# A change to a kernel

A Trainium2 kernel in raw Bass. Each change is traced through the code before it is run; then its result is given, and at the end why.

## The inputs

From the reference program:

~~~python
D_MODEL = 1024
BATCH = 1
SEQ = 256
DEPTH = 1
NSA_WIDTH = D_MODEL // 2
POOL_WIDTH = D_MODEL // 4
SGU_WIDTH = D_MODEL // 4
MIX_WIDTH = NSA_WIDTH + POOL_WIDTH + SGU_WIDTH
NSA_HEADS = 8
NSA_KV_GROUPS = 2
HEADS_PER_GROUP = NSA_HEADS // NSA_KV_GROUPS
HEAD_DIM = NSA_WIDTH // NSA_HEADS
KV_WIDTH = NSA_KV_GROUPS * HEAD_DIM
GATE_WIDTH = NSA_HEADS * 3
CMP_STRIDE = 16
CMP_LEN = 2 * CMP_STRIDE
CMP_HIDDEN = 2 * HEAD_DIM
SEL_BLOCK = 64
SEL_TOPK = 16
N_LOCAL_SEL = 2
SEL_RATIO = SEL_BLOCK // CMP_STRIDE
SEL_AGG = (1.0, 2.0, 2.0, 2.0, 1.0)
FORCE_SCORE = 1e9
WINDOW = 512
Q_BLOCK = 128
REL_BUCKETS = 32
REL_MAX_DIST = 1024
POOL_WINDOWS = (2, 4, 8, 16)
POOL_GROUPS = len(POOL_WINDOWS)
POOL_CH = POOL_WIDTH // POOL_GROUPS
SGU_GROUPS = 4
SGU_CH = SGU_WIDTH // SGU_GROUPS
SGU_CHUNK = 128
IN_WIDTHS = (NSA_WIDTH, KV_WIDTH, KV_WIDTH, KV_WIDTH, KV_WIDTH, KV_WIDTH, KV_WIDTH,
             GATE_WIDTH, POOL_WIDTH, SGU_WIDTH, SGU_WIDTH)
MEM_LEN = 256
def setup_inputs(seed=0):
    out = dict(first_inputs(seed))
    for name, value in second_inputs(seed + 1).items():
        if name != "x":
            out[name + "_2"] = value
    return out
def setup_inputs(seed=0):
    import zlib
    import numpy as np
    out = dict(_drawn_inputs(seed))
    spreads = {}
    factors = {'cmp_b1': 8.0,
     'cmp_b2': 8.0,
     'sgu_norm_b': 8.0,
     'conv_b': 6.864,
     'mlstm_head_norm_w_2': 7.432}
    for name, (base, spread) in spreads.items():
        noise = np.random.default_rng([zlib.crc32(name.encode()), seed]).standard_normal(out[name].shape)
        drawn = base * np.exp(spread * noise) if base else spread * noise
        out[name] = __import__('jax').numpy.asarray(drawn.astype(out[name].dtype))
    for name, factor in factors.items():
        out[name] = (out[name] * factor).astype(out[name].dtype)
    return out
~~~

## The kernel

This version passes the check below. Parts that the changes do not touch are left out, as marked.

~~~python
from contextlib import ExitStack
import concourse.bass as bass
from concourse import mybir
F32 = mybir.dt.float32
F32R = mybir.dt.float32r
ALU = mybir.AluOpType
ACT = mybir.ActivationFunctionType
AX = mybir.AxisListType
P = 128
S = 256
META = 16
T = META + S
D = 1024
KT = D // P
HEADS, GROUPS, HD = 8, 2, 64
# ... lines 16 to 22 left out
LHEADS = 4
EPS = 1e-6
MASKED = -1.0e30
STRIPS = 4
STRIP = P // STRIPS
EDGE, PITCH, FRAME = 48, 320, 64
# ... lines 29 to 41 left out
TILE = {}
_t = 0
for _name, _n in _LAYOUT:
    TILE[_name] = _t
# ... lines 46 to 64 left out
ACT_LSTM = ACT_CONV + E_TILES
SQ_H1, SQ_FINAL = 32, 40
EARLY = 3
WARM, WARM_SPREAD = 2, 2
# ... lines 69 to 76 stand in the diff
    return slice(k * w, (k + 1) * w) if isinstance(k, int) else bass.ds(k * w, w)
class Chain:
    def __init__(self, eng, sem):
        self.eng, self.sem, self.count = eng, sem, 0
# ... lines 81 to 86 left out
    def note(self, ins):
        ins.then_inc(self.sem, 1)
        self.count += 1
        return ins
    def wait(self):
        self.eng.wait_ge(self.sem, self.count + self.earlier)
    def link(self, ins):
        self.note(ins)
        self.wait()
def build(nc, weights, x_in, mem_in, meta_in, params, final_gain, rel_bias, onehot, out, bias_rows):
    with ExitStack() as ctx:
        def sb(name, shape, dt=F32):
            return ctx.enter_context(nc.sbuf_tensor(name, shape, dt))
        def sem(name):
            return ctx.enter_context(nc.semaphore(name))
        def psum(name, cols):
            return ctx.enter_context(nc.psum_tensor(name, [P, cols], F32))
# ... lines 104 to 116 left out
        ident = sb("ident", [P, P])
# ... lines 118 to 126 left out
        small = sb("small", [P, 160])
# ... lines 128 to 130 left out
        def ar(off, *dims):
            n = 1
            for d in dims:
                n *= d
            v = AR[:, off:off + n]
            if len(dims) == 1:
                return v
            if len(dims) == 2:
                return v.rearrange("p (a b) -> p a b", a=dims[0])
            if len(dims) == 3:
                return v.rearrange("p (a b c) -> p a b c", a=dims[0], b=dims[1])
            return v.rearrange("p (a b c d) -> p a b c d", a=dims[0], b=dims[1], c=dims[2])
        bias = ar(0, HEADS, S)
# ... lines 144 to 178 left out
        squares = [ar(at, 512) for at in (3072, 4608, 5120, 5632)]
# ... lines 180 to 204 left out
        lk = yv.rearrange("p (a b) -> p a b", a=KT)
        lq = sqv[:, 0:2048].rearrange("p (a b) -> p a b", a=KT)
        def heads_of(part):
            flat = part[:, :, :].rearrange("p a b -> p (a b)") if len(part.shape) == 3 else part
# ... lines 209 to 218 stand in the diff
        G = ar(7192, 2, 512)
        PF = ar(8216, L_PARTS)
# ... lines 221 to 227 stand in the diff
        gF = ar(6960, T)
        gA = ar(7232, T)
        gM = ar(7504, T)
        gone = ar(7776, T)
        lf = ar(8048, T)
        negM = ar(8448, T)[0:LHEADS, :]
        negFM = rstd_m[0:LHEADS, :]
        rstd_tok = small[:, 62:64]
        token_root = small[:, 60:62]
        acol = small[:, 0:12].rearrange("p (a b) -> p a b", a=3)
# ... lines 238 to 244 stand in the diff
        SC = psum("scores", 1024)
        PTB = psum("turned", 1024)
        OB = [psum("outs0", 512), psum("outs1", 512)]
        def spread(w):
# ... lines 249 to 288 left out
            sem("scores"), sem("max_ready"), sem("exped"), sem("probs"), sem("turned"), sem("copied"), sem("outs"))
        m_scores, m_max, m_exped, m_probs, m_turned, m_copied, m_outs = (
            sem("m_scores"), sem("m_max"), sem("m_exped"), sem("m_probs"), sem("m_turned"), sem("m_copied"), sem("m_outs"))
        f_init, f_gelu = sem("f_init"), sem("f_gelu")
        c_sig = sem("c_sig")
        g_raw, g_ln, g_rows, g_turned, g_cols = (
            sem("g_raw"), sem("g_ln"), sem("g_rows"), sem("g_turned"), sem("g_cols"))
        g_split, em_ready = sem("g_split"), sem("em_ready")
        l_vturned, l_vhi, l_vcopied = sem("l_vturned"), sem("l_vhi"), sem("l_vcopied")
        l_scores, l_decay, l_masked, l_weighted, l_phi, l_probs, l_num = (
            sem("l_scores"), sem("l_decay"), sem("l_masked"), sem("l_weighted"), sem("l_phi"), sem("l_probs"), sem("l_num"))
        l_den, l_squared, l_mean, l_root, l_scaled = (
            sem("l_den"), sem("l_squared"), sem("l_mean"), sem("l_root"), sem("l_scaled"))
        z_sig, z_freed, l_gated, l_turned = sem("z_sig"), sem("z_freed"), sem("l_gated"), sem("l_turned")
        rows_half, rows_squared, rows_based, rows_root, rows_rstd, rows_left, rows_right, rows_turned = (
# ... lines 304 to 309 left out
        def acc(t):
            return ACC[t % 2]
        def wide_acc(name, r, w):
            return acc(TILE[name] + r)[:, 0:w] if r < 2 else SC[:, (r - 2) * 512:(r - 2) * 512 + w]
        def pool_part(r, j):
            rows = slice(r * HD, (r + 1) * HD)
            return rows, acc(TILE["pool_mix"] + r)[rows, j * S:(j + 1) * S]
        def out_acc(m):
            return (SC[:, 0:S], SC[:, 512:512 + S], OB[0][:, 0:S])[m] if m < EARLY else acc(TILE["w_out"] + m)[:, 0:S]
# ... lines 319 to 324 left out
        def wait_evacuated(eng, t, i=0):
            eng.wait_ge(evacuated[t % 2], t // 2 + 1 + 2 * i)
# ... lines 327 to 333 left out
        def tile_cols(k, w):
            at = EDGE + k * (S if w == S else PITCH)
# ... lines 336 to 358 left out
        block = ctx.enter_context(nc.Block())
# ... lines 360 to 397 left out
        def _(pool):
            chain = Chain(pool, pool_steps)
            def sum_squares(ready, lo):
                ready(0)
                for m in range(1, KT - 1):
                    ready(m)
                    ins = nc.gpsimd.tensor_tensor(SS[:, lo:T], SQ[:, 0, lo:T] if m == 1 else SS[:, lo:T], SQ[:, m, lo:T], ALU.add)
# ... lines 405 to 407 left out
            def rest(pre, lo, h, l):
                for k in range(1, KT, 2):
                    pool.wait_ge(normed_hi, 8 * pre + k + 1)
                    nc.gpsimd.tensor_tensor(l(k), SQ[:, k, lo:T], h(k).bitcast(F32), ALU.subtract).then_inc(rest_pool, 1)
# ... lines 412 to 416 left out
            nc.gpsimd.affine_select(out=pick[:, :], in_=pick[:, :], compare_op=ALU.not_equal, fill=1.0, base=0,
                                    pattern=[[-STRIP, STRIPS]], channel_multiplier=1).then_inc(consts_ready, 1)
            nc.gpsimd.affine_select(out=ident[:, :], in_=ident[:, :], compare_op=ALU.not_equal, fill=1.0, base=0,
                                    pattern=[[-1, P]], channel_multiplier=1).then_inc(consts_ready, 1)
            chain.link(nc.gpsimd.affine_select(out=sel[:, :, :], in_=sel[:, :, :], compare_op=ALU.not_equal, fill=1.0, base=0,
                                               pattern=[[-1, LHEADS], [0, P]], channel_multiplier=1))
            nc.gpsimd.affine_select(out=sel[:, :, :], in_=sel[:, :, :], compare_op=ALU.not_equal, fill=1.0, base=-STRIP,
                                    pattern=[[-1, LHEADS], [0, P]], channel_multiplier=1).then_inc(consts_ready, 1)
# ... lines 425 to 429 left out
            nc.gpsimd.memset(Sc[:, 0, :, CMP_FIRST:NCMP], MASKED).then_inc(sc_masked, 1)
            pool.wait_ge(late_loaded, 16)
            sw = col("sgu_w", 0, 512).rearrange("p (h t) -> p h t", h=4)
            nc.gpsimd.affine_select(out=sw, in_=sw, compare_op=ALU.is_ge, fill=0.0, base=0,
                                    pattern=[[0, 4], [1, P]], channel_multiplier=-1).then_inc(sgu_masked, 1)
# ... lines 435 to 439 left out
            for j, done in enumerate((CHUNK["qa"], CHUNK["cmp"] + 1, CHUNK["cmp"] + 3, CHUNK["qb"])):
                wait_chunk(pool, done)
                pool.dma_start(bias[:, 2 * j:2 * j + 2, :],
# ... lines 443 to 447 left out
            def ffn_pool(p, i, hidden, rest):
# ... lines 449 to 452 left out
                nc.gpsimd.tensor_tensor(rest, Ft[:, p % 2, :], hidden.bitcast(F32), ALU.subtract).then_inc(act_lo, 1)
            with pool.Fori(0, 8) as i:
                for p in (0, 1):
# ... lines 456 to 471 stand in the diff
        def _(act):
            chain = Chain(act, act_steps)
            def hi(n, i=0):
# ... lines 475 to 477 left out
                nc.scalar.activation(w_hi[:, n % SLOTS, :], raw[:, n % SLOTS, :], ACT.Copy).then_inc(hi_ready, 1)
# ... lines 479 to 481 left out
            def load_root():
                nc.scalar.activation(small[:, 157:158], eps_col, ACT.Sqrt)
            def take_token_root(e):
                act.wait_ge(stat_ready, e + 1)
                nc.scalar.activation(token_root, OB[1][:, 0:2], ACT.Sqrt, bias=eps_col).then_inc(root_ready, 1)
            def take_root(e, w, loaded=False, stat=OB[1]):
# ... lines 488 to 490 left out
                nc.scalar.activation(root[:, 0:w // STRIPS], stat[:, 0:w // STRIPS], ACT.Sqrt, bias=eps_col).then_inc(root_ready, 1)
            def keep_rstd(e, w):
                act.wait_ge(rstd_spread, e + 1)
                nc.scalar.activation(rstd[:, T - w:T], spread(w), ACT.Copy).then_inc(rstd_ready, 1)
            def to_hi(pre, lo, dst, k):
                act.wait_ge(normed, k + 1)
                nc.scalar.activation(dst(k), SQ[:, k, lo:T], ACT.Copy).then_inc(normed_hi, 1)
            def to_hi_and_square(lo, u, gain, fill=None):
                for k in range(0, KT, 2):
                    for j in (k, k + 1):
                        act.wait_ge(x_updated, KT * u + j + 1)
                        nc.scalar.activation(XH[:, j, X_EDGE:X_EDGE + T - lo], XR[:, j, lo:T], ACT.Copy, scale=col(gain, j)).then_inc(raw_hi, 1)
# ... lines 503 to 505 left out
            def to_y(t, m, gain, n, src=None):
# ... lines 507 to 513 left out
                else:
                    wait_chunk(act, n)
                    nc.scalar.activation(Y[:, m, META:T], src, ACT.Copy, scale=col(gain, m)).then_inc(y_ready, 1)
# ... lines 517 to 549 left out
            for k in range(KT):
                if k % 4 == 0:
                    act.wait_ge(x_loaded[k // 4], 16)
                nc.scalar.activation(XH[:, k, X_EDGE:X_EDGE + T - META], XR[:, k, META:T], ACT.Copy, scale=col("g_mix_pre", k)).then_inc(normed_hi, 1)
# ... lines 554 to 563 left out
            nc.scalar.activation(rstd_tok, OB[0][:, S:S + 2], ACT.Copy).then_inc(token_rstd, 1)
            def shift(v, name):
                wait_evacuated(act, TILE[name])
                for g in range(GROUPS):
                    nc.scalar.activation(KC2[HD:P, v, g, 0:S - 1], KC2[0:HD, v, g, 1:S], ACT.Copy).then_inc(shifted, 1)
# ... lines 569 to 572 left out
            nc.scalar.activation(AH[:, 2048:3072], RF[:, :, :, :, :].rearrange("p a b c d -> p (a b c d)"), ACT.Copy).then_inc(rf_hi, 1)
# ... lines 574 to 577 left out
            nc.scalar.activation(vec[0:HEADS, :], PTB[0:HEADS, 512:1024], ACT.Copy).then_inc(bias_copied, 1)
            hi(9)
            def swap(j, name):
                wait_evacuated(act, TILE[name])
                for a, b in ((0, HD), (HD, 0)):
                    nc.scalar.activation(kS[a:a + HD, j, :], kT[b:b + HD, j, :], ACT.Copy).then_inc(swapped, 1)
# ... lines 584 to 593 left out
            nc.scalar.activation(rstd_m[:, 0:S], spread_mem(), ACT.Copy).then_inc(mem_rstd, 1)
            act.wait_ge(cmp_hidden, 1)
            nc.scalar.activation(hk, OB[1][:, 0:32], ACT.Gelu_apprx_tanh, bias=col("cmp_b1", 0)).then_inc(cmp_copied, 1)
            act.wait_ge(hc_zero, 1)
            for r in range(4):
                nc.scalar.activation(hc[:, :, r, 0:NCMP], OB[0][:, 0:32].rearrange("p (g c) -> p g c", g=2)[:, :, 0:NCMP],
                                     ACT.Gelu_apprx_tanh, bias=col("cmp_b1", 1)).then_inc(cmp_copied, 1)
# ... lines 601 to 673 left out
            for r in range(2):
                for j in range(2):
                    rows, mixed = pool_part(r, j)
# ... lines 677 to 712 left out
            def m_copy(h):
# ... lines 714 to 716 left out
                nc.scalar.activation(PTm[:, h % 2, :, :], PTB[:, (h % 2) * 512:(h % 2) * 512 + 512].rearrange("p (m t) -> p m t", m=2),
                                     ACT.Copy).then_inc(m_copied, 1)
            def m_hi(h):
                act.wait_ge(m_outs, h + 1)
                nc.scalar.activation(AH[:, EDGE + 2 * h * S:EDGE + (2 * h + 2) * S], OB[h % 2][:, :], ACT.Copy).then_inc(act_hi, 1)
# ... lines 722 to 766 left out
            def ffn_hidden(p, i, dst):
                act.wait_ge(act_ready, p + 1 + 2 * i)
                nc.scalar.activation(dst, Ft[:, p % 2, :], ACT.Copy).then_inc(act_hi, 1)
# ... lines 770 to 789 left out
            def conv_act(i, order=range(4)):
# ... lines 791 to 799 left out
                nc.scalar.activation(a_hi(i, T), Fc, ACT.Copy).then_inc(act_hi, 1)
# ... lines 801 to 804 left out
            for m in range(KT):
# ... lines 806 to 809 left out
                nc.scalar.activation(XH[:, m, X_EDGE:X_EDGE + T], XR[:, m, :], ACT.Copy, scale=col("g_mlstm", m)).then_inc(raw_hi, 1)
# ... lines 811 to 815 left out
            for m in range(KT):
                ahead(CHUNK["lk"] + m)
                to_hi(PRE_H1, 0, l_in(AH, 0), m)
            for m in range(KT):
                ahead(CHUNK["lq"] + m)
                if m == 0:
                    wait_evacuated(act, TILE["lgates"])
                    nc.scalar.activation(gx[0:36, :], gx[0:36, :], ACT.Identity, bias=col("gate_b")[0:36]).then_inc(g_raw, 1)
                    act.wait_ge(g_raw, 1)
                    chain.link(nc.scalar.activation(ge[32:36, :], gx[32:36, :], ACT.Abs))
                    chain.link(nc.scalar.activation(ge[32:36, :], ge[32:36, :], ACT.Exp, scale=-1.0))
                    nc.scalar.activation(gl[32:36, :], ge[32:36, :], ACT.Ln, bias=ones_1[32:36, 0:1]).then_inc(g_ln, 1)
            def decay(h):
                act.wait_ge(l_scores, h + 1)
                if h == 0:
                    act.wait_ge(g_cols, 1)
                    nc.scalar.activation(em, em, ACT.Exp).then_inc(em_ready, 1)
# ... lines 833 to 863 stand in the diff
                    v_hi(m - 2)
                if m == 6:
                    decay(0)
# ... lines 867 to 876 left out
            def l_hi(h):
                for v in range(4):
                    act.wait_ge(l_turned, 2 * h + v // 2 + 1)
                    nc.scalar.activation(l_out(AH, 4 * h + v), SC[:, v * S:(v + 1) * S], ACT.Copy,
                                         scale=col("head_norm", 4 * h + v)).then_inc(act_hi, 1)
            for h in range(LHEADS):
# ... lines 883 to 898 left out
                nc.scalar.activation(lroot, msq, ACT.Sqrt, bias=eps_col, scale=1.0 / 512).then_inc(l_root, 1)
# ... lines 900 to 928 left out
            for b in range(2):
# ... lines 930 to 934 left out
                nc.scalar.activation(final[:, b, 0:512], scaled[:, b, :], ACT.Copy, scale=small[:, 48 + b:49 + b]).then_inc(final_ready[b], 1)
        @block.tensor
        def _(pe):
# ... lines 938 to 1030 left out
            def side_by_side(count, n, t, o, xh, xl, u):
                for c in range(count):
                    begin(n + c, t + c, True, depth=2 if c < 2 else 4)
                for first in range(0, KT, 2):
                    for k in (first, first + 1):
                        cols = slice(k * P, (k + 1) * P)
# ... lines 1037 to 1041 left out
                    for k in (first, first + 1):
                        cols = slice(k * P, (k + 1) * P)
# ... lines 1044 to 1073 left out
            def pair_tokens(n, t, xh, xl, between=None, second=None, bank=None, depth=2, high=False):
# ... lines 1075 to 1082 left out
                for b in range(2):
# ... lines 1084 to 1086 left out
                    for k in range(KT):
                        if between and b == 0 and k == KT // 2:
                            between()
                        cols = slice(k * P, (k + 1) * P)
# ... lines 1091 to 1133 left out
            for c in range(2):
# ... lines 1135 to 1137 left out
                for k in range(KT):
                    j, cols = KT * c + k, slice(k * P, (k + 1) * P)
                    rows = slice(2048 + 64 * j, 2048 + 64 * (j + 1))
# ... lines 1141 to 1198 left out
            def qk(h):
# ... lines 1200 to 1208 left out
                for b in range(2):
                    for c in range(2):
                        rows = slice(c * HD, (c + 1) * HD)
# ... lines 1212 to 1382 left out
            stat_sum(NORM_H1, 2, lambda: pe.wait_ge(sq_ready, SQ_H1 + KT), T)
            for m in range(KT):
                chunk(CHUNK["lk"] + m, TILE["lk"] + m, xha, xla, T, between=(lambda: spread_rstd(NORM_H1, T)) if m == 0 else None)
            for m in range(KT):
                chunk(CHUNK["lq"] + m, TILE["lq"] + m, l_in(AH, META), l_in(AL, META), S, ready=h1_ready if m == 0 else None)
                if m == 6:
# ... lines 1389 to 1397 stand in the diff
            def l_qk(h):
                if h == 0:
                    pe.wait_ge(g_split, 1)
                    wait_evacuated(pe, TILE["lk"] + 7)
                    wait_evacuated(pe, TILE["lq"] + 7)
                elif h >= 2:
# ... lines 1404 to 1416 stand in the diff
                pe.wait_ge(l_probs, 2 * h + 2)
                for q in (1, 0):
                    if h:
                        if q:
                            pe.wait_ge(l_scaled, 4 * h)
# ... lines 1422 to 1428 stand in the diff
                        products += [(hi, VHI[b][:, h, :]), (hi, VLO[b][:, h, :]), (lo, VHI[b][:, h, :])]
                    for i, (p, v) in enumerate(products):
                        for half in range(2):
                            v_part = v[:, 0:258] if half == 0 else v[:, 258:L_COLS]
                            last = nc.tensor.matmul(num_acc(q, half), p, v_part, start=(i == 0), stop=(i == len(products) - 1))
                    last.then_inc(l_num, 1)
            def l_turn(h):
                for v in range(4):
                    for q in range(2):
                        if v == 0:
                            pe.wait_ge(l_gated, 2 * h + q + 1)
                        last = nc.tensor.transpose(SC[:, v * S + q * P:v * S + (q + 1) * P], G[:, q, v * P:(v + 1) * P], ident[:, :])
                    if v % 2:
                        last.then_inc(l_turned, 1)
            def v_turn(m):
                wait_evacuated(pe, TILE["lv"] + m)
                if m >= 2:
                    pe.wait_ge(l_vcopied, m - 1)
                if m == 0:
# ... lines 1448 to 1455 stand in the diff
                    v_turn(m - 1)
                if m == 4:
                    l_qk(0)
# ... lines 1459 to 1467 left out
            for h in range(LHEADS):
                n, t = CHUNK["oz"] + 8 * h, TILE["oz"] + 2 * h
                o = [acc(t)[:, :], acc(t + 1)[:, :]]
                for c in range(4):
# ... lines 1472 to 1480 left out
                    if c == 2 and h + 1 < LHEADS:
# ... lines 1482 to 1512 left out
        def _(dve):
            chain = Chain(dve, vec_steps)
            V = nc.vector
            def lo(n, i=0):
                dve.wait_ge(hi_ready, n + 1 + 4 * i)
                s = n % SLOTS
                V.tensor_tensor(w_lo[:, s, :], raw[:, s, :], w_hi[:, s, :].bitcast(F32), ALU.subtract).then_inc(lo_ready, 1)
# ... lines 1520 to 1527 left out
            def apply_norm(pre, gain, a, r, h, l, k):
# ... lines 1529 to 1532 left out
                if k >= 0 and (pre == PRE_X or k % 2 == 0):
                    dve.wait_ge(normed_hi, 8 * pre + k + 1)
                    V.tensor_tensor(l(k), SQ[:, k, a:T], h(k).bitcast(F32), ALU.subtract).then_inc(normed_lo, 1)
            def raw_rest(u, gain, a, k):
                dve.wait_ge(raw_hi, 8 * u + k + 1)
                V.scalar_tensor_tensor(out=XL[:, k, X_EDGE:X_EDGE + T - a], in0=XR[:, k, a:T], scalar=col(gain, k),
                                       in1=XH[:, k, X_EDGE:X_EDGE + T - a].bitcast(F32), op0=ALU.mult, op1=ALU.subtract).then_inc(raw_lo, 1)
            def post_norm(e, update, gain, a, first=None, between=None):
# ... lines 1541 to 1550 left out
                def add(k, scaled, n=2):
                    dve.wait_ge(vec_steps, scaled)
                    V.tensor_tensor(XR[:, k:k + n, META:T], XR[:, k:k + n, META:T], Y[:, k:k + n, META:T], ALU.add).then_inc(x_updated, n)
# ... lines 1554 to 1571 left out
            def rows_ahead(name, u, per):
                for c in range(2 * per):
                    ahead(CHUNK[name] + c)
                    if c == per + 1:
                        dve.wait_ge(rows_squared, 2 * u + 2)
                        V.tensor_scalar(row_base, row_sq, 1.0 / D, EPS, ALU.mult, ALU.add).then_inc(rows_based, 1)
            def rows_update(name, u, update, post, pre, a):
                t = TILE[name]
                for b in range(2):
# ... lines 1581 to 1586 left out
                    V.tensor_scalar(y_rows[:, b, 512:1024], SC[:, span(b, 512)], rstd_b, None, ALU.mult).then_inc(rows_right, 1)
                def add(k):
# ... lines 1589 to 1612 left out
            for v, name in enumerate(("kc", "vc")):
                n, t = CHUNK[name], TILE[name]
                wait_chunk(dve, n)
                for g in range(GROUPS):
                    rows = slice(g * HD, (g + 1) * HD)
# ... lines 1618 to 1686 left out
            for g in range(GROUPS):
                rows = slice(g * HD, (g + 1) * HD)
# ... lines 1689 to 1845 left out
            for r in range(2):
                dve.wait_ge(mix_hi, 4 + 2 * r)
                for j in range(2):
                    rows, mixed = pool_part(r, j)
# ... lines 1850 to 1922 left out
            def ffn_taps(p, v, i):
# ... lines 1924 to 1927 left out
                V.scalar_tensor_tensor(out=dst[:, 2:S], in0=Ut[:, v, 0:S - 2], scalar=taps[:, span(p + 2 * i, 1), 4 * v],
                                       in1=dst[:, 2:S], op0=ALU.mult, op1=ALU.add).then_inc(u_tapped, 1)
# ... lines 1930 to 1951 left out
            def conv_dve(i, first=False, second=False):
# ... lines 1953 to 1966 left out
                V.scalar_tensor_tensor(out=Yc, in0=CX[:, 0:T], scalar=ctaps[:, span(i, 1), 0], in1=Yc, op0=ALU.mult, op1=ALU.add).then_inc(c_conv, 1)
# ... lines 1968 to 1981 left out
                V.tensor_tensor(a_lo(i, T), Fc, a_hi(i, T).bitcast(F32), ALU.subtract).then_inc(act_lo, 1)
# ... lines 1983 to 1990 left out
            for m in range(KT):
# ... lines 1992 to 1994 left out
                freed(V.tensor_tensor(XR[:, m, :], acc(t)[:, 0:T], XR[:, m, :], ALU.add), t)
# ... lines 1996 to 1999 left out
            def lk_tiles(first, end):
                for m in range(first, end):
                    n, t = CHUNK["lk"] + m, TILE["lk"] + m
                    wait_chunk(dve, n)
                    freed(V.tensor_tensor(lk[:, m, :], acc(t)[:, 0:T], rstd[:, :], ALU.mult), t)
# ... lines 2005 to 2008 left out
            freed(V.tensor_tensor(gx[0:36, :], acc(t)[0:36, 0:T], rstd[0:36, :], ALU.mult), t)
# ... lines 2010 to 2012 left out
            for m in range(KT):
                n, t = CHUNK["lq"] + m, TILE["lq"] + m
                wait_chunk(dve, n)
                freed(V.tensor_scalar(lq[:, m, :], acc(t)[:, 0:S], S ** -0.5, None, ALU.mult), t)
                ahead(n)
# ... lines 2018 to 2028 stand in the diff
                    chain.note(V.tensor_scalar(lf[32:36, :], gx[32:36, :], 0.0, None, ALU.min))
                    chain.wait()
                    dve.wait_ge(g_ln, 1)
                    chain.link(V.tensor_tensor(lf[0:LHEADS, :], lf[32:36, :], gl[32:36, :], ALU.subtract))
                if m == 3:
                    chain.link(V.tensor_tensor_scan(gF[0:LHEADS, :], gone[0:LHEADS, :], lf[0:LHEADS, :], 0.0, ALU.mult, ALU.add))
                    V.tensor_tensor(gA[0:LHEADS, :], gx[0:LHEADS, :], gF[0:LHEADS, :], ALU.subtract).then_inc(g_rows, 1)
                    dve.wait_ge(g_rows, 1)
                    chain.link(V.tensor_tensor_scan(gM[0:LHEADS, :], gone[0:LHEADS, :], gA[0:LHEADS, :], 0.0, ALU.mult, ALU.max))
                if m == 4:
                    V.tensor_scalar(negM, gM[0:LHEADS, :], -1.0, None, ALU.mult).then_inc(g_rows, 1)
                    dve.wait_ge(g_rows, 2)
                    V.tensor_tensor(negFM, negM, gF[0:LHEADS, :], ALU.subtract).then_inc(g_rows, 1)
                    chain.link(V.tensor_copy(rows_hl[0:LHEADS, :], negM[:, META:T]))
                    V.tensor_tensor(rows_hl[STRIP:STRIP + LHEADS, :], negM[:, META:T], rows_hl[0:LHEADS, :].bitcast(F32),
# ... lines 2044 to 2088 stand in the diff
                    l_weights(0)
                if m == 12:
                    probs_lo(0)
            v_lo(E_TILES - 2)
# ... lines 2093 to 2101 left out
            def l_lo(h):
                for v in range(4):
                    e = 4 * h + v
                    dve.wait_ge(act_hi, base_hi + 4 * h + 2 * (v // 2) + 2)
                    V.scalar_tensor_tensor(out=l_out(AL, e), in0=SC[:, v * S:(v + 1) * S], scalar=col("head_norm", e),
                                           in1=l_out(AH, e).bitcast(F32), op0=ALU.mult, op1=ALU.subtract).then_inc(act_lo, 1)
            for h in range(LHEADS):
# ... lines 2109 to 2113 left out
                dve.wait_ge(em_ready, 1)
# ... lines 2115 to 2119 left out
                chain.wait()
# ... lines 2121 to 2124 left out
                chain.wait()
# ... lines 2126 to 2156 left out
                chain.wait()
            gate_z(LHEADS - 1)
            for c in range(16):
# ... lines 2160 to 2162 left out
                if c == 10:
# ... lines 2164 to 2170 left out
                    chain.wait()
                    last.then_inc(half_based, 1)
            for b in range(2):
                dve.wait_ge(final_root, b + 1)
                V.reciprocal(small[:, 48 + b:49 + b], small[:, 46 + b:47 + b]).then_inc(final_rstd, 1)
# ... lines 2176 to 2181 left out
def _pack_weights(np, a):
    ar = np.arange
# ... lines 2184 to 2191 left out
    def deep(w):
        rows = [w[r:r + D] for r in range(0, w.shape[0], D)]
# ... lines 2194 to 2219 left out
    lq, lk, lv, lo, lz, lg = np.split(a["mlstm_in_w_2"][0], [1024, 2048, 4096, 6144, 8192], axis=1)
# ... lines 2221 to 2228 left out
def _pack_params(np, a):
    def cols(v):
        return v.reshape(-1, P).T
    def rows(v):
# ... lines 2233 to 2295 left out
~~~

## The check

Each version is built for the chip and then run in the instruction-level simulator with its race detector on. The run must end, and the outputs must be finite and agree with the reference within bounds. A version can fail by a data race, a semaphore race, a deadlock, NaN or inf, wrong values, a read of memory that it has not written, or a refusal by the build. The simulator fills memory that was never written with NaN and refuses most reads of bytes that still belong to an earlier tile.

## Change 1, to the kernel above

~~~diff
--- before.py
+++ after.py
@@ -69,8 +69,10 @@
 WARM_START = 10
 L_COLS, V_PITCH = 514, 544
 L_PARTS = S + S + P
-L_META, L_FIRST, L_SECOND = slice(0, S), slice(S, 2 * S), slice(2 * S, L_PARTS)
-META_ROWS = 96
+L_TAIL, L_FIRST, L_SECOND = slice(0, 2 * META), slice(S, 2 * S), slice(2 * S, L_PARTS)
+TAIL_ROWS = 3 * STRIP
+TAIL = slice(P - META, P)
+UNMASKED = 1.0e30
 def query(j):
     return (CHUNK["qa"], TILE["qa"]) if j == 0 else (CHUNK["qb"] + j - 1, TILE["qb"] + j - 1)
 def span(k, w):
@@ -209,10 +211,15 @@
             return flat[:, 0:LHEADS * V_PITCH].rearrange("p (h c) -> p h c", h=LHEADS)[:, :, 0:L_COLS]
         VHI, VLO = [heads_of(part) for part in (XH, XL)], [heads_of(part) for part in (AH, AL)]
         mh_flat, ml_flat = MH_all[:, M_EDGE:M_EDGE + KT * S], ML_all[:, M_EDGE:M_EDGE + KT * S]
-        def v_meta(h, rows=slice(0, META_ROWS)):
+        def v_tail(h, rows=slice(0, TAIL_ROWS)):
             return mh_flat[rows, h * L_COLS:(h + 1) * L_COLS] if h < 3 else ml_flat[rows, 0:L_COLS]
         PL = mh_flat[:, 3 * L_COLS:3 * L_COLS + S + P]
         PH = ml_flat[:, L_COLS:L_COLS + L_PARTS]
+        def tails(v):
+            return v.rearrange("p (q c) -> p q c", q=2)[:, :, TAIL]
+        def pair(v):
+            return v.rearrange("p (q c) -> p q c", q=2)
+        PH_tail = tails(PH[0:TAIL_ROWS, 0:S])
         rows_hl = ml_flat[0:STRIP + LHEADS, 1154:1154 + S]
         selr = ml_flat[0:STRIP + LHEADS, 1410:1410 + LHEADS * P].rearrange("p (h c) -> p h c", h=LHEADS)
         so = ar(6168, 2, 512)
@@ -221,7 +228,7 @@
         Dl = ar(9880, L_PARTS)
         late = cst[:, LATE + T:LATE + T + 1024]
         tz = late.rearrange("p (a b) -> p a b", a=2)
-        lvT = late[:, 0:2 * (META_ROWS + S)].rearrange("p (a b) -> p a b", a=2)
+        lvT = late[:, 0:2 * (TAIL_ROWS + S)].rearrange("p (a b) -> p a b", a=2)
         gx = ar(6144, T)
         ge = ar(6416, T)
         gl = ar(6688, T)
@@ -238,7 +245,7 @@
         em = small[:, 64:72]
         den, rden, rden2, ssq, msq, lroot, rroot, lscale = (small[:, a:a + w] for a, w in (
             (72, 2), (74, 2), (76, 2), (78, 4), (82, 2), (84, 2), (86, 2), (88, 2)))
-        absent = small[:, 90:91]
+        tail_mask = ar(8856, 2 * META)
         y_rows = yv[:, 0:2048].rearrange("p (b f) -> p b f", b=2)
         row_sq, row_sq2, row_root, row_base, row_rstd = (small[:, a:a + 2] for a in (100, 102, 104, 106, 108))
         ACC = [psum("acc0", 512), psum("acc1", 512)]
@@ -456,16 +463,27 @@
                     ffn_pool(p, i, a_hi(p + 2 * i), a_lo(p + 2 * i))
             for p in range(16, FFN_TILES):
                 ffn_pool(p, 0, ffn_hi(p), ffn_lo(p))
+            chain.link(nc.gpsimd.memset(tail_mask[0:TAIL_ROWS, :], UNMASKED))
+            for a in range(0, TAIL_ROWS, STRIP):
+                block = tail_mask[a:a + STRIP, :]
+                chain.link(nc.gpsimd.affine_select(out=block, in_=block, compare_op=ALU.is_ge, fill=0.0, base=0,
+                                                   pattern=[[1, 2 * META]], channel_multiplier=-1))
+                second = block[:, META:2 * META]
+                chain.link(nc.gpsimd.affine_select(out=second, in_=second, compare_op=ALU.is_ge, fill=0.0, base=-META,
+                                                   pattern=[[0, META]], channel_multiplier=1))
             with pool.Fori(0, E_TILES) as i:
                 pool.wait_ge(c_conv, i + 1)
                 nc.gpsimd.tensor_tensor(Yc, Yc, rstd[:, :], ALU.mult).then_inc(c_scaled, 1)
             sum_squares(lambda m: pool.wait_ge(sq_ready, SQ_H1 + m + 1), 0)
             rest(PRE_H1, 0, l_in(AH, 0), l_in(AL, 0))
             for h in range(LHEADS):
-                pool.wait_ge(l_decay, 3 * h + 3)
+                pool.wait_ge(l_decay, 3 * h + 1)
+                nc.gpsimd.tensor_tensor(Dl[0:TAIL_ROWS, L_TAIL], Dl[0:TAIL_ROWS, L_TAIL], tail_mask[0:TAIL_ROWS, :],
+                                        ALU.min).then_inc(l_masked, 1)
                 for at in (S, 2 * S):
+                    pool.wait_ge(l_decay, 3 * h + 1 + at // S)
                     nc.gpsimd.affine_select(out=Dl[:, at:at + P], in_=Dl[:, at:at + P], compare_op=ALU.is_ge, fill=0.0,
-                                            base=0, pattern=[[1, P]], channel_multiplier=-1).then_inc(l_masked, 1)
+                                            base=META, pattern=[[1, P]], channel_multiplier=-1).then_inc(l_masked, 1)
             pool.wait_ge(l_num, 2 * LHEADS)
             pool.dma_start(final_row, final_gain).then_inc(row_loaded, 16)
         @block.scalar
@@ -833,31 +851,31 @@
                 else:
                     act.wait_ge(l_weighted, 3 * h)
                 rows = SC[:, 640:640 + S]
-                nc.scalar.activation(Dl[0:META_ROWS, L_META], rows[0:META_ROWS, :], ACT.Exp,
-                                     bias=acol[0:META_ROWS, 2, h:h + 1]).then_inc(l_decay, 1)
+                nc.scalar.activation(pair(Dl[0:TAIL_ROWS, L_TAIL]), tails(rows[0:TAIL_ROWS, :]), ACT.Exp,
+                                     bias=acol[0:TAIL_ROWS, 2, h:h + 1]).then_inc(l_decay, 1)
                 nc.scalar.activation(Dl[:, L_FIRST], rows, ACT.Exp, bias=acol[:, 0, h:h + 1]).then_inc(l_decay, 1)
                 nc.scalar.activation(Dl[:, L_SECOND], rows[:, P:S], ACT.Exp, bias=acol[:, 1, h:h + 1]).then_inc(l_decay, 1)
             def probs_hi(h):
                 act.wait_ge(l_weighted, 3 * h + 3)
                 if h:
                     act.wait_ge(l_num, 2 * h)
-                nc.scalar.activation(PH[0:META_ROWS, L_META], PF[0:META_ROWS, L_META], ACT.Copy).then_inc(l_phi, 1)
+                nc.scalar.activation(PH_tail, pair(PF[0:TAIL_ROWS, L_TAIL]), ACT.Copy).then_inc(l_phi, 1)
                 nc.scalar.activation(PH[:, S:L_PARTS], PF[:, S:L_PARTS], ACT.Copy).then_inc(l_phi, 1)
             def v_hi(m):
                 act.wait_ge(l_vturned, m + 1)
                 o, c = OB[m % 2], v_cols(m % 4)
                 for b in range(2):
                     nc.scalar.activation(VHI[b][:, m // 4, c], o[:, b * P:(b + 1) * P], ACT.Copy).then_inc(l_vhi, 1)
-                nc.scalar.activation(v_meta(m // 4)[:, c], o[0:META_ROWS, 2 * P:3 * P], ACT.Copy).then_inc(l_vhi, 1)
+                nc.scalar.activation(v_tail(m // 4)[:, c], o[0:TAIL_ROWS, 2 * P:3 * P], ACT.Copy).then_inc(l_vhi, 1)
             for m in range(E_TILES):
                 n, t = CHUNK["lv"] + m, TILE["lv"] + m
                 ahead(n)
                 wait_chunk(act, n)
                 if m >= 2:
                     act.wait_ge(l_vturned, m - 1)
-                chain.note(nc.scalar.activation(lvT[:, m % 2, 0:META_ROWS].rearrange("p (a b) -> p a b", b=STRIP),
-                                                acc(t)[:, 0:STRIP].unsqueeze(1).to_broadcast([P, META_ROWS // STRIP, STRIP]), ACT.Copy))
-                last = nc.scalar.activation(lvT[:, m % 2, META_ROWS:META_ROWS + S], acc(t)[:, META:T], ACT.Copy)
+                chain.note(nc.scalar.activation(lvT[:, m % 2, 0:TAIL_ROWS].rearrange("p (a q c) -> p a q c", q=2, c=META),
+                                                tails(acc(t)[:, META:T]).unsqueeze(1).to_broadcast([P, TAIL_ROWS // STRIP, 2, META]), ACT.Copy))
+                last = nc.scalar.activation(lvT[:, m % 2, TAIL_ROWS:TAIL_ROWS + S], acc(t)[:, 0:S], ACT.Copy)
                 chain.wait()
                 freed(last, t)
                 if m >= 2:
@@ -1389,9 +1407,9 @@
                     pe.wait_ge(g_rows, 3)
                     unit = ident[0:LHEADS, 0:LHEADS]
                     for b in range(2):
-                        nc.tensor.transpose(OB[0][:, 4 * b:4 * b + 4], gA[0:LHEADS, META + b * P:META + (b + 1) * P], unit)
-                    for a in range(0, META_ROWS, STRIP):
-                        nc.tensor.matmul(OB[0][a:a + STRIP, 8:12], gA[0:LHEADS, 0:STRIP], unit, start=True, stop=True)
+                        nc.tensor.transpose(OB[0][:, 4 * b:4 * b + 4], gA[0:LHEADS, b * P:(b + 1) * P], unit)
+                    for a in range(0, TAIL_ROWS, STRIP):
+                        nc.tensor.matmul(OB[0][a:a + STRIP, 8:12], tails(gA[0:LHEADS, META:T]), unit, start=True, stop=True)
                     for b in range(2):
                         last = nc.tensor.transpose(OB[0][:, 12 + 4 * b:16 + 4 * b], negFM[:, META + b * P:META + (b + 1) * P], unit)
                     last.then_inc(g_turned, 1)
@@ -1404,13 +1422,13 @@
                     pe.wait_ge(act_lo, ACT_LSTM + 4 * (h - 1))
                 nc.tensor.matmul(SC[:, 640:640 + S], selr[:, h, :], rows_hl, start=True, stop=True)
                 for j in range(2):
-                    nc.tensor.matmul(SC[:, 0:S], lk[:, 2 * h + j, META:META + P], lq[:, 2 * h + j, :], start=(j == 0), stop=(j == 1))
+                    nc.tensor.matmul(SC[:, 0:S], lk[:, 2 * h + j, 0:P], lq[:, 2 * h + j, :], start=(j == 0), stop=(j == 1))
                 for j in range(2):
-                    for a in range(0, META_ROWS, STRIP):
-                        nc.tensor.matmul(SC[a:a + STRIP, S:2 * S], lk[:, 2 * h + j, 0:STRIP], lq[:, 2 * h + j, :],
+                    for a in range(0, TAIL_ROWS, STRIP):
+                        nc.tensor.matmul(pair(SC[a:a + STRIP, S:S + 2 * META]), tails(lk[:, 2 * h + j, META:T]), tails(lq[:, 2 * h + j, :]),
                                          start=(j == 0), stop=(j == 1))
                 for j in range(2):
-                    last = nc.tensor.matmul(SC[:, 512:512 + P], lk[:, 2 * h + j, META + P:T], lq[:, 2 * h + j, P:S],
+                    last = nc.tensor.matmul(SC[:, 512:512 + P], lk[:, 2 * h + j, P:S], lq[:, 2 * h + j, P:S],
                                             start=(j == 0), stop=(j == 1))
                 last.then_inc(l_scores, 1)
             def l_pv(h):
@@ -1422,7 +1440,7 @@
                         else:
                             pe.wait_ge(z_freed, 2 * h)
                     cols = slice(q * P, (q + 1) * P)
-                    products = [(PH[0:META_ROWS, L_META][:, cols], v_meta(h))]
+                    products = [(PH[0:TAIL_ROWS, cols], v_tail(h))]
                     for b in range(q + 1):
                         c = cols if b == 0 else slice(S, S + P)
                         hi, lo = PH[:, S:L_PARTS][:, c], PL[:, c]
@@ -1448,8 +1466,8 @@
                     pe.wait_ge(g_cols, 1)
                 o = OB[m % 2]
                 for b in range(2):
-                    nc.tensor.transpose(o[:, b * P:(b + 1) * P], lvT[:, m % 2, META_ROWS + b * P:META_ROWS + (b + 1) * P], ident[:, :])
-                nc.tensor.transpose(o[0:META_ROWS, 2 * P:3 * P], lvT[:, m % 2, 0:META_ROWS], ident[:, :]).then_inc(l_vturned, 1)
+                    nc.tensor.transpose(o[:, b * P:(b + 1) * P], lvT[:, m % 2, TAIL_ROWS + b * P:TAIL_ROWS + (b + 1) * P], ident[:, :])
+                nc.tensor.transpose(o[0:TAIL_ROWS, 2 * P:3 * P], lvT[:, m % 2, 0:TAIL_ROWS], ident[:, :]).then_inc(l_vturned, 1)
             for m in range(E_TILES):
                 chunk(CHUNK["lv"] + m, TILE["lv"] + m, l_in(AH, 0), l_in(AL, 0), T)
                 if m >= 1:
@@ -2018,11 +2036,7 @@
                 if m == 1:
                     dve.wait_ge(consts_ready, 7)
                     chain.note(V.tensor_copy(selr, sel[:, :, :]))
-                    chain.note(V.memset(rows_hl.bitcast(F32), 0.0))
-                    chain.note(V.memset(absent[0:META_ROWS, :], MASKED))
-                    chain.wait()
-                    for a in range(0, META_ROWS, STRIP):
-                        chain.note(V.memset(absent[a:a + META, :], 0.0))
+                    chain.link(V.memset(rows_hl.bitcast(F32), 0.0))
                 if m == 2:
                     chain.note(V.memset(gone[0:LHEADS, :], 1.0))
                     dve.wait_ge(g_raw, 1)
@@ -2044,45 +2058,46 @@
                                     ALU.subtract).then_inc(g_split, 1)
                 if m == 7:
                     dve.wait_ge(g_turned, 1)
-                    chain.note(V.tensor_scalar(acol[0:META_ROWS, 2, :], OB[0][0:META_ROWS, 8:12], absent[0:META_ROWS, :], None, ALU.add))
+                    chain.note(V.tensor_copy(acol[0:TAIL_ROWS, 2, :], OB[0][0:TAIL_ROWS, 8:12]))
                     chain.note(V.tensor_copy(em, OB[0][:, 12:20]))
                     last = V.tensor_copy(acol[:, 0:2, :], OB[0][:, 0:8].rearrange("p (a b) -> p a b", a=2))
                     chain.wait()
                     last.then_inc(g_cols, 1)
             def l_weights(h):
                 dve.wait_ge(l_scores, h + 1)
-                dve.wait_ge(l_decay, 3 * h + 3)
                 if h:
                     dve.wait_ge(l_phi, 2 * h)
-                V.tensor_tensor(PF[0:META_ROWS, L_META], SC[0:META_ROWS, S:2 * S], Dl[0:META_ROWS, L_META], ALU.mult).then_inc(l_weighted, 1)
-                dve.wait_ge(l_masked, 2 * h + 2)
+                dve.wait_ge(l_masked, 3 * h + 1)
+                V.tensor_tensor(PF[0:TAIL_ROWS, L_TAIL], SC[0:TAIL_ROWS, S:S + 2 * META], Dl[0:TAIL_ROWS, L_TAIL], ALU.mult).then_inc(l_weighted, 1)
+                dve.wait_ge(l_masked, 3 * h + 3)
                 V.tensor_tensor(PF[:, L_FIRST], SC[:, 0:S], Dl[:, L_FIRST], ALU.mult).then_inc(l_weighted, 1)
                 V.tensor_tensor(PF[:, L_SECOND], SC[:, 512:512 + P], Dl[:, L_SECOND], ALU.mult).then_inc(l_weighted, 1)
             def probs_lo(h):
                 dve.wait_ge(l_phi, 2 * h + 2)
-                lows = slice(2 * STRIP, META_ROWS)
+                lows = slice(2 * STRIP, TAIL_ROWS)
                 V.tensor_tensor(PL, PF[:, S:L_PARTS], PH[:, S:L_PARTS].bitcast(F32), ALU.subtract).then_inc(l_probs, 1)
-                V.tensor_tensor(PH[lows, L_META], PF[lows, L_META], PH[lows, L_META].bitcast(F32), ALU.subtract).then_inc(l_probs, 1)
+                V.tensor_tensor(PH_tail[lows], pair(PF[lows, L_TAIL]), PH_tail[lows].bitcast(F32), ALU.subtract).then_inc(l_probs, 1)
             def v_lo(m):
                 dve.wait_ge(l_vhi, 3 * m + 3)
                 o, c = OB[m % 2], v_cols(m % 4)
                 lows = slice(STRIP, 2 * STRIP)
                 for b in range(2):
                     chain.note(V.tensor_tensor(VLO[b][:, m // 4, c], o[:, b * P:(b + 1) * P], VHI[b][:, m // 4, c].bitcast(F32), ALU.subtract))
-                last = V.tensor_tensor(v_meta(m // 4, lows)[:, c], o[lows, 2 * P:3 * P], v_meta(m // 4, lows)[:, c].bitcast(F32), ALU.subtract)
+                last = V.tensor_tensor(v_tail(m // 4, lows)[:, c], o[lows, 2 * P:3 * P], v_tail(m // 4, lows)[:, c].bitcast(F32), ALU.subtract)
                 chain.wait()
                 last.then_inc(l_vcopied, 1)
             for m in range(E_TILES):
                 ahead(CHUNK["lv"] + m)
                 if m == 0:
+                    chain.note(V.memset(PH[0:TAIL_ROWS, 0:S].bitcast(F32), 0.0))
                     for b in range(2):
                         for part, value in ((VHI[b], 1.0), (VLO[b], 0.0)):
                             chain.note(V.memset(part[:, :, S:S + 1].bitcast(F32), value))
                             chain.note(V.memset(part[:, :, S + 1:S + 2].bitcast(F32), 0.0))
                     for h in range(LHEADS):
                         for k, value in enumerate((1.0, 0.0, 1.0)):
-                            chain.note(V.memset(v_meta(h, slice(k * STRIP, (k + 1) * STRIP))[:, S:S + 1].bitcast(F32), value))
-                        chain.note(V.memset(v_meta(h)[:, S + 1:S + 2].bitcast(F32), 0.0))
+                            chain.note(V.memset(v_tail(h, slice(k * STRIP, (k + 1) * STRIP))[:, S:S + 1].bitcast(F32), value))
+                        chain.note(V.memset(v_tail(h)[:, S + 1:S + 2].bitcast(F32), 0.0))
                 if m >= 2:
                     v_lo(m - 2)
                 if m == 8:
~~~

### Trace

1. The hunks in order.
- Constants: `L_META` becomes `L_TAIL` (0:32), `META_ROWS` becomes `TAIL_ROWS` (96), `TAIL` is 112:128, and `UNMASKED` is new.
- Views: `v_tail`, `tails`, `pair`, `PH_tail` over `PH[0:96, 0:256]`.
- `lvT` is renamed in size only (704 columns).
- `absent` goes; `tail_mask = ar(8856, 32)` arrives.
- Pool: builds `tail_mask`; per head one `min` and two selects, so `l_masked` rises by 3 instead of 2.
- ScalarE: tail Exp, `PH_tail` copy, `v_tail` copy, and both `lvT` fills.
- TensorE: gate turns, score products, the tail product in `l_pv`, and `v_turn`.
- VectorE: `absent` memsets removed, `acol` copied plainly, new waits in `l_weights`, new `probs_lo` shapes, and a memset of `PH[0:96, 0:256]`.

2. Do the new key blocks still cover the causal set? Query q sits at position 16+q. Keys are now 0..127, 128..255 and a tail. Block 0 keeps s <= 16+q, which `base=META, pattern=[[1, P]], channel_multiplier=-1` gives for q < 128; later queries see all 128 keys. Block 1, key 128+s, with query 128+q' needs s <= 16+q', the same select at 2S. Queries 112..127 also need keys 128..143, and queries 240..255 need 256..271. `tails(v[:, META:T])` picks offsets 112..127 and 240..255 past 16, which are exactly 128..143 and 256..271. Coverage closes with no key counted twice, subject to the tail mask.

3. Tail mask by hand. A strip has rows r = 0..31 and columns c = 0..31. The first select keeps c-r >= 0. Row 0 keeps all; row 15 keeps c >= 15; row 16 keeps c >= 16; row 31 keeps c = 31. The second, on columns 16..31 with `base=-META` and multiplier 1, keeps r >= 16. So rows 0..15 survive only at c = r..15, rows 16..31 only at c = r..31. For r = 3, key 131 meets query 115 (position 131) first: correct. `ALU.min` with 1e30 leaves a valid decay and with 0 makes a masked one 0, also where the Exp overflowed to +inf. The running max in `gM` covers each permitted `gA`, so valid decays do not exceed about 1. Values close.

4. Pool legality and order. The memset, selects and `min` touch only SBUF, at start partitions 0, 32 and 64. The Trainium skill (GPSIMD engine) warns that consecutive Pool instructions do not order the eight cores; each mask instruction uses `chain.link`, which waits on it. The name `block` is local to the Pool function, while the decorators read the outer one. Closed.

5. Who else uses columns 8856..8887 of `AR`? `PF` ends at 8216+640 = 8856, and `Dl` starts at 9880. `G` ends at 8216, `negM` at 8720, `lf` at 8320. `squares` end at 6144. None of the printed views meets the mask. The views of the FFN and convolution stages are left out, so the range's earlier and middle life cannot be settled; no printed line conflicts.

6. `l_decay` and `l_masked`. ScalarE adds 3 to `l_decay` per head, in FIFO order. For h = 0 Pool waits 1, then 2 and 3 (`at // S` is 1, then 2); for h = 2: 7, 8, 9; for h = 3: 10, 11, 12. `l_masked` reaches 1, 2, 3 for h = 0 and 10, 11, 12 for h = 3; VectorE waits 3h+1 and 3h+3, matching. The removed VectorE wait on `l_decay` is covered: Pool raises 3h+3 only after waiting `l_decay` 3h+3, which includes the unmasked half of `L_FIRST`. Overwriting `Dl` in the next head is held by `act.wait_ge(l_weighted, 3 * h)`. No cycle appears.

7. Does the earlier tail multiply collide in PSUM? VectorE now may read `SC[0:96, 256:288]` while ScalarE still reads `rows = SC[:, 640:896]`. With 512 fp32 per bank, those are bank 0 and bank 1. The PSUM page of the Trainium skill says different banks run clean. Closed.

8. Score groups. In bank 0, `SC[:, 0:S]` finishes both j before the tail's j = 0 starts, so clearing its bits harms nothing. The three strips a = 0, 32, 64 lie in separate quadrants, and j = 1 accumulates on each strip's own columns. The shapes are 128x(2x16) stationary, 128x(2x16) moving and 32x(2x16) output. All partitions come from dim 0, with element steps after it. The two-run stationary operand is new; its encoding fits step/count pairs, though the builder's own check is not printed. The gate product has a 4x(2x16) stationary operand and 4 moving columns into `OB[0][a:a+32, 8:12]`: consistent.

9. Unwritten bytes in `PH`? `l_pv` reads `PH[0:96, cols]`, all 128 columns, of which ScalarE writes only 16. The rest comes from `V.memset(PH[0:TAIL_ROWS, 0:S].bitcast(F32), 0.0)` at m = 0. That is `chain.note`, waited in `v_lo(0)` at m = 2 by `chain.wait()`. `l_weights(0)` stands later, so `probs_hi(0)`, which waits `l_weighted` 3, writes after the zeros. The range 514..769 of `ml_flat` misses `v_tail(3)` (0..513) and `rows_hl` (1154 on). The old loop wrote `v_meta(3)` in the same tensor at this point, and `rows_hl` was already written there in the earlier `lq` loop, so this is no earlier reuse. Columns outside the tail stay zero for all heads.

10. Precision strips. Strip 0 is hi by hi, strip 1 uses V lo (`slice(STRIP, 2 * STRIP)`), strip 2 uses P lo (`slice(2 * STRIP, TAIL_ROWS)`). The denominator column in `v_tail` is 1, 0, 1, matching. `probs_lo` waits `l_phi` 2h+2 before rewriting strip 2; `l_pv` waits `l_probs` 2h+2. `probs_hi(h)` rewrites `PH_tail` after `l_num` 2h. Closed.

11. `lvT`. The output is [128, 3, 2, 16]; the input is a [128, 2, 16] PSUM view broadcast over 3: partition plus three free dims, within a 4-D pattern. The second fill puts keys 0..255 at 96..351, which `v_turn` reads as two 128-column blocks. `freed` still puts its increment on `last`, the second fill, which covers the first fill too. `v_tail` takes 96 rows from the third transpose. Closed.

12. Removed `absent`: the printed reader is replaced by a copy of `OB[0][0:96, 8:12]` after `g_turned`, and TensorE wrote all 96 rows. The `link` on `rows_hl` waits for `selr` too. Queries (`negM`, `negFM`) keep the META offset, rightly.

13. Weighing: no printed line shows a fault. The riskiest access is the full-width read of `PH`, closed by the memset and `l_pv`'s wait for `l_probs`. What remains is the unseen occupancy of `AR` at 8856 (a possible race) and the builder's view of the two-run stationary operand. The forecast is a pass.

Verdict before the run: it passes the check (chance of passing: 72 in 100).

### Result

The version was refused by the build.

~~~text
AssertionError: tensor_tensor on nc.gpsimd: min with in0 dt.float32, in1 dt.float32 and out dt.float32 has no Pool-engine datapath: with a floating-point out the Pool engine runs only pow, or add, subtract and mult on floating-point inputs (neuron-cc: NCC_IBIR766 "the Pool engine only supports pow/add/subtract/mult for float TensorTensor", or NCC_IXCG966 / NCC_IXCG083 when in0 is a 32- or 64-bit integer); use nc.vector.tensor_tensor
  line 2308, in kernel: build(nc, *args, out, bias_rows)
  line 404, in build: @block.gpsimd
  line 481, in _: nc.gpsimd.tensor_tensor(Dl[0:TAIL_ROWS, L_TAIL], Dl[0:TAIL_ROWS, L_TAIL], tail_mask[0:TAIL_ROWS, :],
~~~

## Trying a fix

The message refuses line 481: `nc.gpsimd.tensor_tensor` with `ALU.min`, where in0, in1 and out are all float32. For a `tensor_tensor` with a floating-point output Pool runs only pow, or add, subtract and mult on floating-point inputs. The change added that line; before it, Pool ran only the two selects per head. Step 4 checked memory, partitions and core order, but not the operation. Multiplying by `tail_mask` is no substitute, since an Exp that overflowed to +inf times 0 gives NaN. The minimum therefore belongs on VectorE, in `l_weights`, beside its only reader. It needs a completed mask and Exp, and a wait between the minimum and the product. Pool's `l_masked` then rises by two per head, so the waits become `2 * h + 2`. The other printed Pool `tensor_tensor` calls use add, subtract or mult.

~~~diff
--- before.py
+++ after.py
@@ -478,7 +478,4 @@
             rest(PRE_H1, 0, l_in(AH, 0), l_in(AL, 0))
             for h in range(LHEADS):
-                pool.wait_ge(l_decay, 3 * h + 1)
-                nc.gpsimd.tensor_tensor(Dl[0:TAIL_ROWS, L_TAIL], Dl[0:TAIL_ROWS, L_TAIL], tail_mask[0:TAIL_ROWS, :],
-                                        ALU.min).then_inc(l_masked, 1)
                 for at in (S, 2 * S):
                     pool.wait_ge(l_decay, 3 * h + 1 + at // S)
@@ -2068,7 +2065,7 @@
                 if h:
                     dve.wait_ge(l_phi, 2 * h)
-                dve.wait_ge(l_masked, 3 * h + 1)
+                dve.wait_ge(l_masked, 2 * h + 2)
+                chain.link(V.tensor_tensor(Dl[0:TAIL_ROWS, L_TAIL], Dl[0:TAIL_ROWS, L_TAIL], tail_mask[0:TAIL_ROWS, :], ALU.min))
                 V.tensor_tensor(PF[0:TAIL_ROWS, L_TAIL], SC[0:TAIL_ROWS, S:S + 2 * META], Dl[0:TAIL_ROWS, L_TAIL], ALU.mult).then_inc(l_weighted, 1)
-                dve.wait_ge(l_masked, 3 * h + 3)
                 V.tensor_tensor(PF[:, L_FIRST], SC[:, 0:S], Dl[:, L_FIRST], ALU.mult).then_inc(l_weighted, 1)
                 V.tensor_tensor(PF[:, L_SECOND], SC[:, 512:512 + P], Dl[:, L_SECOND], ALU.mult).then_inc(l_weighted, 1)
~~~

`l_masked` at 2h+2 follows Pool's waits for `l_decay` 3h+3 and for the finished mask, so VectorE's minimum reads completed data. `chain.link` orders its result before the product, and `l_weighted` still holds the next Exp. Four extra `vec_steps` increments matter only if a left-out line fixes a count. The build stopped early, so the two-run matmul operands and other engines' new shapes are untested, as is the occupancy of `AR` at 8856. A pass is still likelier. Chance of passing: 66 in 100.

The patched version was refused by the build.

~~~text
AssertionError: matmul: the stationary operand (lhsT) lowers to [[10600, 4], [128, 2], [1, 16]], which must be a [K, M] pattern with exactly one free dimension (got 3 dims including the partition dim); slice or rearrange lhsT so its free dims merge (the compiler back end: "RHS AP can only have one free dimension")
  line 2305, in kernel: build(nc, *args, out, bias_rows)
  line 951, in build: @block.tensor
  line 1409, in _: nc.tensor.matmul(OB[0][a:a + STRIP, 8:12], tails(gA[0:LHEADS, META:T]), unit, start=True, stop=True)
~~~

### A second try, on top of the first

The first fault is gone: Pool and ScalarE now build, and TensorE shows a fault it hid. At line 1409 `tails(gA[0:LHEADS, META:T])` lowers to `[128, 2], [1, 16]`, two free dimensions where a stationary operand may have one. The change set this off; before, the operand was `gA[0:LHEADS, 0:STRIP]`. Step 8 allowed it. `tails(lk[:, 2 * h + j, META:T])` repeats the slip. For the gate, VectorE can pack both runs into `lf[0:LHEADS, 0:32]`, dead once its scan is linked. For the scores no copy is needed. Columns 0..15 use keys 128..159 and columns 16..31 use keys 240..271, so rows 0..15 hold 128..143 and rows 16..31 hold 256..271; `tail_mask` zeroes the others. Each column half must finish both j before the next starts and clears its bits.

~~~diff
--- before.py
+++ after.py
@@ -1407,5 +1407,5 @@
                         nc.tensor.transpose(OB[0][:, 4 * b:4 * b + 4], gA[0:LHEADS, b * P:(b + 1) * P], unit)
                     for a in range(0, TAIL_ROWS, STRIP):
-                        nc.tensor.matmul(OB[0][a:a + STRIP, 8:12], tails(gA[0:LHEADS, META:T]), unit, start=True, stop=True)
+                        nc.tensor.matmul(OB[0][a:a + STRIP, 8:12], lf[0:LHEADS, 0:2 * META], unit, start=True, stop=True)
                     for b in range(2):
                         last = nc.tensor.transpose(OB[0][:, 12 + 4 * b:16 + 4 * b], negFM[:, META + b * P:META + (b + 1) * P], unit)
@@ -1421,8 +1421,10 @@
                 for j in range(2):
                     nc.tensor.matmul(SC[:, 0:S], lk[:, 2 * h + j, 0:P], lq[:, 2 * h + j, :], start=(j == 0), stop=(j == 1))
-                for j in range(2):
-                    for a in range(0, TAIL_ROWS, STRIP):
-                        nc.tensor.matmul(pair(SC[a:a + STRIP, S:S + 2 * META]), tails(lk[:, 2 * h + j, META:T]), tails(lq[:, 2 * h + j, :]),
-                                         start=(j == 0), stop=(j == 1))
+                for q in range(2):
+                    at, first = S + q * META, P + q * (P - META)
+                    for j in range(2):
+                        for a in range(0, TAIL_ROWS, STRIP):
+                            nc.tensor.matmul(SC[a:a + STRIP, at:at + META], lk[:, 2 * h + j, first:first + STRIP],
+                                             lq[:, 2 * h + j, (q + 1) * P - META:(q + 1) * P], start=(j == 0), stop=(j == 1))
                 for j in range(2):
                     last = nc.tensor.matmul(SC[:, 512:512 + P], lk[:, 2 * h + j, P:S], lq[:, 2 * h + j, P:S],
@@ -2046,4 +2048,5 @@
                     V.tensor_tensor(gA[0:LHEADS, :], gx[0:LHEADS, :], gF[0:LHEADS, :], ALU.subtract).then_inc(g_rows, 1)
                     dve.wait_ge(g_rows, 1)
+                    chain.note(V.tensor_copy(pair(lf[0:LHEADS, 0:2 * META]), tails(gA[0:LHEADS, META:T])))
                     chain.link(V.tensor_tensor_scan(gM[0:LHEADS, :], gone[0:LHEADS, :], gA[0:LHEADS, :], 0.0, ALU.mult, ALU.max))
                 if m == 4:
~~~

Every changed stationary operand now has one free dimension of 32. The copy into `lf` is waited for before `negM` is issued, hence before TensorE's `g_rows` 3. Unwanted score rows are finite and meet a zero from `tail_mask`. No accumulation group reopens after another in its quadrant. Left open are VectorE's untested build, one more `vec_steps` increment, and the unseen use of `AR` at 8856. A pass is likelier than not. Chance of passing: 68 in 100.

The patched version passed the check.

The run confirms both repairs in the simulator; the patched version was not run on a chip. It also builds the VectorE block and raises no race over `AR` at 8856 or over the added `vec_steps` increments. The patch cures the fault and keeps the new key blocks. In exchange, the tail's product waits until Pool has done both selects, where change 1 let it start before them. The pass does not show that this later wait is needed.

## Why change 1 failed

The rule that decides the first refusal is the message's: `tensor_tensor` on the Pool engine has no float `min`. Before the change these lines were safe because masking there was done with `affine_select`, and the absent rows by `absent` added on VectorE.

The second refusal has its own rule, again from the builder's message: a stationary operand is a [K, M] pattern with exactly one free dimension. A pattern of runs that cannot merge has two, even though an operand's general encoding can hold them. Before the change the gate and score products took contiguous key slices such as `0:STRIP`, so the question did not arise. The printed tail gate and tail score products both broke the rule. The moving operand and the output are not named in it.

Both are refusals while the program is traced; no wait, schedule or value is involved.

On a chip. The build refuses this version, so no program exists and nothing reaches a chip.

The trace in hindsight. Step 4 went wrong first. Under "Pool legality and order" it wrote "The memset, selects and `min` touch only SBUF, at start partitions 0, 32 and 64" and closed. It tested memory, partitions and ordering, and assumed that the Pool engine has every ALU operation on float32. Step 3's values for `ALU.min` do not depend on the engine, and the patched version keeps that operation.

The printed code held a hint, though not the rule: the other `nc.gpsimd.tensor_tensor` calls printed use `ALU.add`, `ALU.subtract` and `ALU.mult`, so `min` was the one operation new among them.

Step 8 named the two-run stationary operand as new and left the builder's check open, but then called the gate product "consistent". The second run refused exactly that product. The doubt was well placed and deserved more weight in the chance. The counts in steps 6, 7 and 9 hold on a recount.

Step 13 kept that doubt and the occupancy of `AR`, on which the patched version raised no error, and omitted the Pool operation. Its "no printed line shows a fault" was wrong.

To carry over. When a change adds a `tensor_tensor` on Pool with a floating-point out, check the ALU operation itself as well as memory, partitions and ordering: by the message only pow, add, subtract and mult are accepted there, and `min` is not. When it gives a matmul a stationary operand made of separate runs, check that the free dimensions merge into one.
